# A change to a kernel

A Trainium2 kernel in Tile. Each change is traced through the code before it is run; then its result is given, and at the end why.

## The inputs

From the reference program:

~~~python
D_MODEL = 1024
BATCH = 1
SEQ = 2048
DEPTH = 2
GRID_W = 64
CTX_LEN = 256
N_MIXERS = 3
NORM_EPS = 1e-6
A_WIDTH = 2 * D_MODEL
A_CHUNK = 128
A_GROUPS = 8
B_WIDTH = 2 * D_MODEL
B_WINDOWS = (2, 4, 8, 16)
B_GROUP_W = B_WIDTH // len(B_WINDOWS)
C_HEAD_DIM = 64
C_Q_HEADS = D_MODEL // C_HEAD_DIM
C_KV_HEADS = C_Q_HEADS // 4
C_GROUP = C_Q_HEADS // C_KV_HEADS
C_QW = C_Q_HEADS * C_HEAD_DIM
C_KVW = C_KV_HEADS * C_HEAD_DIM
C_WINDOW = 128
C_BLOCK = 128
ROPE_THETA = 10000.0
kernel_name = 'hybrid_gmlp_pool_swa_prefix_dit'
_first_inputs = setup_inputs
_narrow_inputs = setup_inputs
~~~

The reference program's inputs, by name, type and shape:

~~~text
x: float32 [1, 2048, 1024]
c: float32 [1, 1024]
ctx: float32 [1, 256, 1024]
c_ctx: float32 [1024]
ada_w: float32 [2, 1024, 3072]
ada_b: float32 [2, 3072]
norm_g: float32 [2, 1024]
final_g: float32 [1024]
gmlp_w_in: float32 [1, 1024, 6144]
gmlp_vnorm_g: float32 [1, 2048]
gmlp_vnorm_b: float32 [1, 2048]
gmlp_w_s: float32 [1, 8, 128, 128]
gmlp_b_s: float32 [1, 8, 128]
gmlp_w_out: float32 [1, 2048, 1024]
pool_w_in: float32 [1, 1024, 4096]
pool_w_grp: float32 [1, 4, 512, 512]
pool_scale: float32 [1, 2048]
pool_w_out: float32 [1, 2048, 1024]
attn_w_in: float32 [0, 1024, 2560]
attn_sink: float32 [0, 16]
attn_w_out: float32 [0, 1024, 1024]
~~~

## The kernel

This version passes the check below.

~~~python
from collections import deque
from contextlib import ExitStack
from functools import partial
import numpy as np
import concourse.bass as bass
import concourse.tile as tile
from concourse import mybir
from concourse.masks import make_identity
from concourse._compat import with_exitstack
F32 = mybir.dt.float32
F32R = mybir.dt.float32r
AF = mybir.ActivationFunctionType
ALU = mybir.AluOpType
P = 128
D = 1024
L = 2048
KD = D // P
NC = 16
TB = 512
W2 = 2 * TB
WIN = (2, 4, 8, 16)
EPS = 1e-6
SMALL = (("c", KD), ("ada_b0", 24), ("ada_b1", 24), ("norm_g0", KD), ("norm_g1", KD),
         ("vn_g", NC), ("vn_b", NC), ("pool_scale", NC), ("final_g", KD))
NPAIR = 10
LAST = ((W2 - 8, 388), (W2 + 380, 388), (W2 + 768, 256))
class Stream:
    LEAD = 4
    def __init__(self):
        self.jobs, self.ready, self.loaded, self.made, self.ahead = [], {}, 0, 0, 3
    def add(self, *jobs):
        self.jobs.extend(jobs)
        return list(range(len(self.jobs) - len(jobs), len(self.jobs)))
    def make(self, n=1):
        for _ in range(n):
            while self.loaded < min(len(self.jobs), self.made + 1 + self.LEAD):
                load = self.jobs[self.loaded][0]
                if load is not None:
                    load()
                self.loaded += 1
            if self.made < len(self.jobs):
                self.ready[self.made] = self.jobs[self.made][1]()
                self.made += 1
    def get(self, i):
        self.make(max(0, i + self.ahead + 1 - self.made))
        return self.ready[i]
@with_exitstack
def hybrid_kernel(ctx: ExitStack, tc: tile.TileContext, a: dict):
    nc = tc.nc
    cst = ctx.enter_context(tc.tile_pool(name="cst", bufs=1))
    big = ctx.enter_context(tc.tile_pool(name="big", bufs=1))
    pair_pool = ctx.enter_context(tc.tile_pool(name="pair", bufs=NPAIR))
    raw_pool = ctx.enter_context(tc.tile_pool(name="raw", bufs=4))
    sp = ctx.enter_context(tc.tile_pool(name="sp", bufs=2))
    ps = ctx.enter_context(tc.tile_pool(name="ps", bufs=8, space=bass.MemoryType.PSUM))
    dram = ctx.enter_context(tc.tile_pool(name="dram", bufs=1, space=bass.MemoryType.DRAM))
    wf_d = dram.tile([8, 2, P, 2, 4, P], F32, name="wf_d")
    t_d = dram.tile([2, 8, 2, P, W2], F32, name="t_d")
    x1_d = dram.tile([KD, P, L], F32, name="x1_d")
    x2_d = dram.tile([KD, P, W2], F32, name="x2_d")
    s_d = dram.tile([NC, P, L], F32, name="s_d")
    y_d = dram.tile([NC, P, L], F32, name="y_d")
    mx_d = dram.tile([NC, P, L], F32, name="mx_d")
    gs_d = dram.tile([NC, P, L], F32, name="gs_d")
    hs_d = dram.tile([4, 4, P, TB], F32, name="hs_d")
    bt_d = dram.tile([P, L], F32, name="bt_d")
    BIG = {"A": 6, "V": 4, "Q": 2, "X": 2}
    def bigtile(tag, dtype=F32R, name="big"):
        return big.tile([P, W2 * 2], dtype, name=name, tag=tag, bufs=BIG[tag])
    wk = None
    WK = {}
    def work(tag, width=512):
        return wk.tile([P, WK[tag][0]], F32, name=tag, tag=tag, bufs=WK[tag][1])[:, 0:width]
    def bank(name="ps"):
        return ps.tile([P, 512], F32, name=name, tag="ps")
    def part(pair, *idx):
        return tuple(t[idx] for t in pair)
    every = slice(None)
    def mm3(out, w, x, first, last):
        nc.tensor.matmul(out, w[0], x[0], start=first, stop=False)
        nc.tensor.matmul(out, w[0], x[1], start=False, stop=False)
        nc.tensor.matmul(out, w[1], x[0], start=False, stop=last)
    def put(pair, src):
        nc.scalar.copy(pair[0], src)
        nc.vector.tensor_sub(pair[1], src, pair[0].bitcast(F32))
    side = deque()
    def do_side(n=1000):
        for _ in range(min(n, len(side))):
            side.popleft()()
    st = Stream()
    def st_load(dst, src):
        st.last = nc.sync.dma_start(dst, src).ins
    def load(dst, src):
        with tc.issue_after(st.last):
            nc.sync.dma_start(dst, src)
    def new_pair():
        return (pair_pool.tile([P, 512], F32R, name="whi", tag="whi"),
                pair_pool.tile([P, 512], F32R, name="wlo", tag="wlo"))
    def raw_tile():
        return raw_pool.tile([P, W2], F32, name="raw", tag="raw")
    def split(src):
        p = new_pair()
        put(p, src)
        return p
    def half_jobs(src, step=W2):
        box = []
        def load():
            box.append(raw_tile())
            for o in range(0, W2, step):
                st_load(box[0][:, o:o + step], src()[:, o:o + step])
        return (load, lambda: split(box[0][:, 0:512])), (None, lambda: split(box[0][:, 512:W2]))
    def halves(src, step=W2):
        return st.add(*half_jobs(src, step))
    ORDER = (1, 2, 4, 6, 7, 5, 3)
    def unit_jobs(q):
        m = {}
        def load():
            r1, r2 = r = [raw_tile(), raw_tile()]
            for kh in range(2):
                st_load(r[kh], q(kh))
            m["b"] = r1[:, 0:512], r1[:, 512:W2], r2[:, 0:512], r2[:, 512:W2]
        def j1():
            return split(m["b"][0])
        def j2():
            return split(m["b"][2])
        def j4():
            b11, b12, b21, b22 = m["b"]
            nc.vector.tensor_sub(b11, b12, b11)
            m["t2"] = work("t2")
            nc.vector.tensor_sub(m["t2"], b22, b11)
            nc.vector.tensor_sub(b21, b21, m["t2"])
            return split(b21)
        def j7():
            b11, b12, b21, b22 = m["b"]
            nc.vector.tensor_sub(b12, b22, b12)
            return split(b12)
        return [(load, j1), (None, j2), (None, j4), (None, lambda: split(m["t2"])), (None, j7),
                (None, lambda: split(m["b"][0])), (None, lambda: split(m["b"][3]))]
    def unit_jobs_made(m, c, q):
        src = ((q, 0, 0), (q, 1, 0), (t_d, 1, 0), (t_d, 1, 1), (t_d, 0, 1), (t_d, 0, 0), (q, 1, 1))
        jobs, box = [], []
        for i, (t, kh, nh) in enumerate(src):
            o = (i % 2) * 512
            def load(i=i, o=o, t=t, kh=kh, nh=nh):
                if i % 2 == 0:
                    box.append(raw_tile())
                src = t_d[m, c, kh] if t is t_d else q(kh)
                st_load(box[-1][:, o:o + 512], src[:, nh * 512:nh * 512 + 512])
            jobs.append((load, lambda i=i, o=o: split(box[i // 2][:, o:o + 512])))
        return jobs
    def two_units(u, g, mixed):
        n = 3 if mixed else len(ORDER)
        i = st.add(*u[:n], *g[:n], *u[n:], *g[n:])
        m = len(ORDER) + n
        return dict(zip(ORDER, i[:n] + i[2 * n:m])), dict(zip(ORDER, i[n:2 * n] + i[m:]))
    def wf(c, kh):
        return wf_d[c, kh].rearrange("p h k n -> p (h k n)")
    def half_job(src):
        box = []
        def load():
            box.append(raw_tile()[:, 0:512])
            st_load(box[0], src())
        return st.add((load, lambda: split(box[0])))[0]
    def fusion_jobs(g):
        rhs, lhs = [], [[], []]
        for kh in range(2):
            for cc in range(4):
                if kh == 0 and cc % 2 == 0:
                    rhs += halves(lambda cc=cc: a["pool_grp"][g, cc // 2], 512 if g == 0 and cc == 0 else W2)
                lhs[kh].append(half_job(lambda kh=kh, cc=cc: a["pool_wpT"][g, cc, :, kh * 512:kh * 512 + 512]))
        return rhs, lhs
    def v_jobs():
        return [[j for i in range(4) for j in halves(lambda n=n, i=i: a["g_wv"][n, i])] for n in range(4)]
    def ug_jobs():
        return [two_units(unit_jobs(lambda kh, c=c: a["g_wu"][c, kh]), unit_jobs(lambda kh, c=c: a["g_wg"][c, kh]), c == 0)
                for c in range(8)]
    def y0_job(c, b):
        box = []
        def load():
            box.append(work("s"))
            st_load(box[0], y_d[c, :, b * TB:(b + 1) * TB])
        return load, lambda: split(box[0])
    def c_jobs(y, w):
        jobs = []
        for c in range(0, NC, 2):
            h = [half_jobs(lambda c=c: w[c]) for c in (c, c + 1)]
            i = st.add(y(c), h[0][0], y(c + 1), h[1][0], h[0][1], h[1][1])
            jobs.append(((i[0], i[2]), (i[1], i[3]), (i[4], i[5])))
        return jobs
    def c0_jobs(b):
        return c_jobs(lambda c: y0_job(c, b), a["g_wo"])
    def y1_job(c, t0, n, pair):
        box = []
        def load():
            for src in (mx_d, gs_d):
                box.append(work("g", n))
                st_load(box[-1], src[c, :, t0:t0 + n])
        def make():
            mx, gs = box
            nc.vector.scalar_tensor_tensor(mx, mx, psc[:, c:c + 1], gs, ALU.mult, ALU.mult)
            p = pair()
            put(p, mx)
            return p
        return load, make
    def c1_jobs(t0, n):
        return c_jobs(lambda c: y1_job(c, t0, n, lambda: part(new_pair(), every, slice(0, n))), a["p_wo"])
    def c2_jobs(t0, n):
        held = []
        def y(c):
            def pair():
                if c % 4 == 0:
                    tag = ("V", "V", "Q", "X")[c // 4]
                    held.append((bigtile(tag), bigtile(tag)))
                return part(held[c // 4], every, slice((c % 4) * 512, (c % 4) * 512 + n))
            return st.add(y1_job(c, t0, n, pair))
        def w(c, h):
            return [half_job(lambda: a["p_wo"][c][:, h * 512:h * 512 + 512])]
        ys, ws = [], [[], []]
        for c in range(NC):
            ys += y(c)
            ws[0] += w(c, 0)
        for c in range(NC):
            ws[1] += w(c, 1)
        return ys, ws
    jf = [fusion_jobs(g) for g in range(4)]
    jv = [v_jobs() for _ in range(2)]
    jug = [ug_jobs()]
    jc0 = [c0_jobs(0)]
    jv += [v_jobs() for _ in range(2)]
    jc0.append(c0_jobs(1))
    jug.append(ug_jobs())
    jc0 += [c0_jobs(2), c0_jobs(3)]
    def pg_jobs():
        return [two_units(unit_jobs_made(0, c, partial(wf, c)),
                          unit_jobs_made(1, c, lambda kh, c=c: a["p_wg"][c, kh]), False) for c in range(8)]
    FIRST = ((0, 508), (508, 508))
    jpg = [pg_jobs()]
    jc1 = [c1_jobs(*s) for s in FIRST]
    jpg.append(pg_jobs())
    jc2 = [c2_jobs(*s) for s in LAST]
    l0_stack = ExitStack()
    wk = l0_stack.enter_context(tc.tile_pool(name="wk0", bufs=1))
    WK.update(g=(512, 9), s=(512, 4), th=(512, 2), t2=(512, 2), ra=(512, 1), x=(512, 3))
    st.ahead = 4
    st.get(0)
    smalls = cst.tile([P, sum(w for _, w in SMALL)], F32, name="smalls")
    nc.gpsimd.dma_start(smalls, a["smalls"])
    small, o = {}, 0
    for name, w in SMALL:
        small[name] = smalls[:, o:o + w]
        o += w
    c_sb, vg, vb, psc, fg = (small[n] for n in ("c", "vn_g", "vn_b", "pool_scale", "final_g"))
    ada_b = [small[f"ada_b{i}"] for i in range(2)]
    norm_g = [small[f"norm_g{i}"] for i in range(2)]
    ident = cst.tile([P, P], F32, name="ident")
    make_identity(nc, ident)
    ones = cst.tile([P, P], F32, name="ones")
    nc.gpsimd.memset(ones, 1.0)
    nhalf = cst.tile([P, 4], F32, name="nhalf")
    nc.gpsimd.memset(nhalf, -0.5)
    for t in (vg, vb, psc):
        nc.gpsimd.tensor_scalar_mul(t, t, 0.5)
    warm = bank("warm")
    for i in range(10):
        nc.tensor.matmul(warm[:, 0:P], ones, ones, start=True, stop=True)
    th8 = cst.tile([P, KD], F32, name="th8")
    nc.scalar.activation(th8, c_sb, AF.Tanh, scale=0.5)
    cond = cst.tile([P, KD], F32, name="cond")
    nc.vector.scalar_tensor_tensor(cond, th8, 1.0, c_sb, ALU.add, ALU.mult)
    nc.vector.tensor_scalar_mul(cond, cond, 0.5)
    mod = [cst.tile([P, 24], F32, name=f"mod{i}") for i in range(2)]
    acol = [cst.tile([P, KD], F32, name=f"acol{i}") for i in range(2)]
    def ahead(n, fetch, places=2):
        got = []
        def get(i):
            while len(got) < min(n, i + 1 + places):
                got.append(fetch(len(got)))
            return got[i]
        return get
    def ada_steps(i, g0, ng, raw, acc_tile):
        box = []
        cols = slice(g0 * P, (g0 + ng) * P)
        def fetch(k):
            r = raw()[:, 0:ng * P]
            load(r, a["ada_w"][i, k, :, cols])
            return r
        row = ahead(KD, fetch)
        def step(k):
            if k == 0:
                box.append(acc_tile())
            acc = box[0][:, 0:ng * P]
            r = row(k)
            if k == 0:
                nc.vector.tensor_scalar_mul(acc, r, cond[:, 0:1])
            else:
                nc.vector.scalar_tensor_tensor(acc, r, cond[:, k:k + 1], acc, ALU.mult, ALU.add)
        def last():
            acc = box[0]
            pm = bank("pm")
            for m in range(ng):
                nc.tensor.matmul(pm[:, m:m + 1], acc[:, m * P:(m + 1) * P], ones[:, 0:1], start=True, stop=True)
            s = slice(g0, g0 + ng)
            nc.vector.tensor_add(mod[i][:, s], pm[:, 0:ng], ada_b[i][:, s])
            if g0 < 16 <= g0 + ng:
                nc.vector.scalar_tensor_tensor(acol[i], mod[i][:, KD:2 * KD], 1.0, norm_g[i], ALU.add, ALU.mult)
        return [partial(row, 0)] + [partial(step, k) for k in range(KD)] + [last]
    def ada_late(i, *gs):
        return [f for g in gs for f in ada_steps(i, g, 4, lambda: work("x"), lambda: work("ra"))]
    def rsqrt(out, v, tmp):
        pw, cols = v.shape
        power = nc.gpsimd.tensor_tensor(out, v, nhalf[:pw, 0:cols], ALU.pow).ins
        nc.vector.tensor_mul(tmp, out, out)
        nc.vector.tensor_mul(tmp, tmp, v)
        nc.vector.tensor_scalar(tmp, tmp, -0.5, 1.5, ALU.mult, ALU.add)
        nc.vector.tensor_mul(out, out, tmp)
        return power
    class Rms:
        def __init__(self, n, acc, sq):
            self.n, self.acc_tag, self.sq_tag = n, acc, sq
        def square(self, x, first):
            n = self.n
            if first:
                self.acc = work(self.acc_tag, n)
                nc.scalar.activation(self.acc, x, AF.Square)
            else:
                sq = work(self.sq_tag, n)
                nc.scalar.activation(sq, x, AF.Square)
                nc.vector.tensor_add(self.acc, self.acc, sq)
        def root(self):
            n = self.n
            nt = (n + P - 1) // P
            pc = bank("pss")
            for t in range(nt):
                w = min(P, n - t * P)
                nc.tensor.matmul(pc[:w, t:t + 1], self.acc[:, t * P:t * P + w], ones[:, 0:1], start=True, stop=True)
            msq = sp.tile([P, 4], F32, name="msq")
            self.r = sp.tile([P, 4], F32, name="r0")
            tmp = sp.tile([P, 4], F32, name="r1")
            for lo_t, hi_t, w in ((0, n // P, P), (n // P, nt, n % P)):
                if hi_t > lo_t:
                    s = slice(lo_t, hi_t)
                    nc.vector.tensor_scalar(msq[:w, s], pc[:w, s], 1.0 / D, EPS, ALU.mult, ALU.add)
                    self.pow = rsqrt(self.r[:w, s], msq[:w, s], tmp[:w, s])
        def diagonals(self):
            n = self.n
            self.dg = []
            for o in range(0, n, P):
                w = min(P, n - o)
                dg = self.acc[:w, o:o + w]
                nc.vector.tensor_scalar_mul(dg, ident[:w, :w], self.r[:w, o // P:o // P + 1])
                self.dg.append(dg)
        def spread(self, keep=False):
            n = self.n
            pr = bank("pr")
            for t, dg in enumerate(self.dg):
                w = min(P, n - t * P)
                nc.tensor.matmul(pr[:, t * P:t * P + w], ones[:w, :], dg, start=True, stop=True)
            if keep:
                self.out = pr[:, 0:n]
                return
            self.out = sp.tile([P, 512], F32, name="rrow", tag="rrow", bufs=2)[:, 0:n]
            nc.scalar.copy(self.out, pr[:, 0:n])
        def steps(self, row):
            def step(d):
                self.square(row(d), d == 0)
            return [partial(step, d) for d in range(KD)] + [self.root, self.diagonals, self.spread]
    def src0(b):
        return lambda d: a["xT"][d, :, b * TB:(b + 1) * TB]
    def src1(b):
        return lambda d: x1_d[d, :, b * TB:(b + 1) * TB]
    def fetched_rms(src, n, acc, sq, wait=0):
        rms = Rms(n, acc, sq)
        def fetch(d):
            x = work(sq, n)
            load(x, src(d))
            return x
        row = ahead(KD, fetch)
        def step(d):
            x = row(d)
            if d == 0:
                rms.square(x, True)
            else:
                nc.scalar.activation(x, x, AF.Square)
                nc.vector.tensor_add(rms.acc, rms.acc, x)
        pause = [lambda: None] * wait
        return rms, ([partial(row, 0)] + [partial(step, d) for d in range(KD)] + pause
                     + [rms.root] + pause + [rms.diagonals] + pause + [rms.spread])
    QN = {"A11": ("A", 0), "A12": ("A", 0), "A22": ("A", 0), "A21": ("Q", 0),
          "S1": ("V", 0), "S3": ("V", 0), "S2": ("Q", 0), "S4": ("X", 0)}
    class Rows:
        def __init__(self, i, src, rms):
            self.i, self.src, self.rms, self.q = i, src, rms, {}
        def quarter(self, name, k):
            if name not in self.q:
                tag = QN[name][0]
                self.q[name] = (bigtile(tag, name=name), bigtile(tag, name=name))
            return part(self.q[name], every, slice(k * 512, k * 512 + 512))
        def fetch(self, half, d, tile_of):
            x = tile_of()
            load(x, self.src[half](d))
            return x
        def modulate(self, half, d, x):
            i = self.i
            nc.vector.tensor_mul(x, x, self.rms[half].out)
            nc.scalar.activation(x, x, AF.Identity, bias=mod[i][:, d:d + 1], scale=acol[i][:, d:d + 1])
        def half_steps(self, half, rows=None):
            row = rows.__getitem__ if rows is not None else ahead(KD, lambda d: self.fetch(half, d, lambda: work("g")))
            def step(d):
                x = row(d)
                self.modulate(half, d, x)
                put(self.quarter(f"A{half + 1}{d // 4 + 1}", d % 4), x)
            return [partial(row, 0)] + [partial(step, d) for d in range(KD)]
        def sum_steps(self, tile_of, quarters=()):
            xs = {}
            def fetch(k):
                if quarters:
                    xs[k] = [self.fetch(h, kh * 4 + k, tile_of) for h in range(2) for kh in range(2)]
            def mods(k):
                if not quarters:
                    xs[k] = []
                    for name in ("A11", "A12", "A21", "A22"):
                        hi, lo = self.quarter(name, k)
                        xs[k].append(tile_of())
                        nc.vector.tensor_add(xs[k][-1], hi.bitcast(F32), lo.bitcast(F32))
                    return
                if k < 3:
                    fetch(k + 1)
                for j, x in enumerate(xs[k]):
                    self.modulate(j // 2, (j % 2) * 4 + k, x)
            def one(k):
                h11, h12, h21, h22 = xs[k]
                for name, x in (("A11", h11), ("A12", h12), ("A22", h22)):
                    if name in quarters:
                        put(self.quarter(name, k), x)
                s = h22
                nc.vector.tensor_add(s, h21, h22)
                put(self.quarter("S1", k), s)
            def two(k):
                h11, h12, h21, s = xs[k]
                nc.vector.tensor_sub(s, s, h11)
                put(self.quarter("S2", k), s)
                nc.vector.tensor_sub(h21, h11, h21)
                put(self.quarter("S3", k), h21)
            def three(k):
                h11, h12, h21, s = xs[k]
                nc.vector.tensor_sub(h12, h12, s)
                put(self.quarter("S4", k), h12)
            return [partial(fetch, 0)] + [partial(f, k) for k in range(4) for f in (mods, one, two, three)]
        def early_sums(self):
            def make(k):
                x = []
                for name in ("A11", "A12", "A21", "A22"):
                    hi, lo = self.quarter(name, k)
                    x.append(work("g"))
                    nc.vector.tensor_add(x[-1], hi.bitcast(F32), lo.bitcast(F32))
                h11, h12, h21, h22 = x
                nc.vector.tensor_add(h22, h21, h22)
                nc.vector.tensor_sub(h21, h11, h21)
                nc.vector.tensor_sub(h11, h22, h11)
                nc.vector.tensor_sub(h12, h12, h11)
                for j, t in enumerate((h11, h21, h22, h12)):
                    nc.gpsimd.dma_start(hs_d[j, k], t)
            names = [(name, j, k) for j, name in enumerate(("S2", "S3", "S1", "S4")) for k in range(4)]
            def fetch(i):
                x = work("x")
                load(x, hs_d[names[i][1], names[i][2]])
                return x
            row = ahead(len(names), fetch)
            def take(i):
                x = row(i)
                put(self.quarter(names[i][0], names[i][2]), x)
            return [partial(make, k) for k in range(4)], [partial(row, 0)] + [partial(take, i) for i in range(len(names))]
        def operand(self, name):
            return [self.quarter(name, k) for k in range(4)]
    NAME = {1: "A11", 6: "S2", 2: "A12", 7: "S3", 4: "A22", 5: "S1", 3: "S4"}
    def unit(rows, idx, dest, done):
        o11, o12, o21, o22 = dest
        held = []
        def step(pn, pace=1):
            w = st.get(idx[pn])
            x = rows.operand(NAME[pn])
            b = bank("pu")
            for k in range(4):
                mm3(b, part(w, every, slice(k * P, (k + 1) * P)), x[k], k == 0, k == 3)
            if pn == 1:
                nc.scalar.copy(o12, b)
            elif pn == 2:
                nc.vector.tensor_add(o11, o12, b)
                done(0)
            elif pn == 4:
                held.append(b)
            elif pn == 6:
                nc.vector.tensor_add(o12, o12, b)
            elif pn == 7:
                nc.vector.tensor_add(o22, o12, b)
                nc.vector.tensor_add(o21, o22, held[0])
                done(2)
            elif pn == 5:
                nc.vector.tensor_add(o22, o22, b)
                nc.vector.tensor_add(o12, o12, b)
                done(3)
            else:
                nc.vector.tensor_add(o12, o12, b)
                done(1)
            do_side(pace)
        return step
    def fuse(g):
        rhs, lhs = jf[g]
        stores = []
        for kh in range(2):
            pf = [bank("pf") for _ in range(4)]
            for cc in range(4):
                x = st.get(rhs[cc])
                w = st.get(lhs[kh][cc])
                for k in range(4):
                    mm3(pf[k], part(w, every, slice(k * P, (k + 1) * P)), x, cc == 0, cc == 3)
                do_side(1 if g < 3 else 5)
            t = bigtile("QAVV"[g], F32, "fst")
            for kk in range(4):
                dst = t[:, kk * 512:kk * 512 + 512]
                nc.scalar.copy(dst, pf[kk])
                stores.append(partial(
                    nc.gpsimd.dma_start,
                    wf_d[(g % 2) * 4:(g % 2) * 4 + 4, kh, :, g // 2, kk, :].rearrange("j p n -> p j n"),
                    dst.rearrange("p (j n) -> p j n", j=4)))
        return stores
    def sum_quarters(m, c, q):
        box = []
        def fetch():
            for kh in range(2):
                for o in (0, 512):
                    box.append(work("g"))
                    load(box[-1], q(kh)[:, o:o + 512])
        def sums():
            b11, b12, b21, b22 = box
            nc.vector.tensor_sub(b11, b12, b11)
            nc.vector.tensor_sub(b12, b22, b12)
            nc.vector.tensor_sub(b22, b22, b11)
            nc.vector.tensor_sub(b21, b21, b22)
            for j in range(4):
                nc.gpsimd.dma_start(t_d[m, c, j // 2, :, (j % 2) * 512:(j % 2) * 512 + 512], box[j])
        return [fetch, sums]
    def paired(jobs):
        f = [g for t in jobs for g in t]
        return f[:1] + [g for i in range(1, len(f) - 1, 2) for g in (f[i + 1], f[i])] + f[-1:]
    xb = []
    def row_start(d):
        if d == len(xb):
            xb.append(work("g"))
            load(xb[d], src0(0)(d))
        return xb[d]
    rms0 = [Rms(TB, "ra", "x")]
    ada = ada_steps(0, 0, 16, lambda: bigtile("V", F32, "araw"), lambda: bigtile("X", F32, "aacc"))
    rs = rms0[0].steps(row_start)
    rows = Rows(0, [src0(0), src0(1)], rms0)
    rest = lambda: None
    side.extend([ada[0], rs[0], rs[1], ada[1], rs[2], rest, ada[2], rs[3], rs[4], ada[3], rs[5], rest, ada[4], rs[6], rs[7], rest, ada[5],
                 rest, ada[6], rs[8], rest, ada[7], rs[9], rest, ada[8], rs[10], ada[9]] + rows.half_steps(0, xb))
    def late(f):
        with tc.issue_after(rms0[0].pow):
            f()
    for g in range(4):
        stores = fuse(g)
        side.extend(partial(late, f) for f in stores)
    do_side()
    def spatial_steps(first):
        box = []
        def fetch():
            box.extend((bigtile("X", F32, "bt"), bigtile("X", F32, "wsT")[:, 0:W2]))
            load(box[1], a["w_sT"])
            if not first:
                load(box[0], bt_d)
        def make():
            bt, wsT = box
            bsb = raw_tile()
            load(bsb, a["b_s"].broadcast_to([P, 8 * P]))
            nc.gpsimd.tensor_scalar_mul(bsb, bsb, 0.5)
            for q in range(2):
                pw = bank("pw")
                nc.tensor.matmul(pw, ones, wsT[:, q * 512:q * 512 + 512], start=True, stop=True)
                for g in range(4 * q, 4 * q + 4):
                    for c in (2 * g, 2 * g + 1):
                        nc.vector.scalar_tensor_tensor(
                            bt[:, c * P:(c + 1) * P], pw[:, (g % 4) * P:(g % 4 + 1) * P], vb[:, c:c + 1],
                            bsb[:, g * P:(g + 1) * P], ALU.mult, ALU.add)
            nc.gpsimd.dma_start(bt_d, bt)
        return box, [fetch, make] if first else [fetch]
    def a_phase(b, rows, sgu):
        st.ahead = 2
        half = b % 2
        h = rows.operand(f"A{half + 1}1") + rows.operand(f"A{half + 1}2")
        v = [bigtile("V", F32, "v") for _ in range(4)]
        bst = [sp.tile([P, 4, 6], F32, name="bst", tag="bst", bufs=4) for _ in range(4)]
        pace = (len(side) + 13) // 14
        for n in range(4):
            for t in range(4):
                pv = bank("pv")
                for k in range(KD):
                    w = st.get(jv[b][n][k])
                    mm3(pv, part(h[k], every, slice(t * P, (t + 1) * P)), w, k == 0, k == KD - 1)
                    if t == 3 and k < 6 and n < 3:
                        st.make()
                nc.scalar.activation(v[t][:, n * 512:(n + 1) * 512], pv, AF.Gelu_apprx_tanh)
                nc.vector.bn_stats(bst[t][:, n, :], v[t][:, n * 512:(n + 1) * 512])
                if n == 3:
                    mv = sp.tile([P, 2], F32, name="mv", tag="mv", bufs=2)
                    nc.vector.bn_aggr(mv, bst[t].rearrange("p a b -> p (a b)"))
                    ve = sp.tile([P, 1], F32, name="ve", tag="ve", bufs=2)
                    nc.vector.tensor_scalar_add(ve, mv[:, 1:2], EPS)
                    rs = sp.tile([P, 1], F32, name="rs", tag="rs", bufs=2)
                    rt = sp.tile([P, 1], F32, name="rt", tag="rt", bufs=2)
                    rsqrt(rs, ve, rt)
                    sh = sp.tile([P, 1], F32, name="sh", tag="sh", bufs=2)
                    nc.vector.tensor_scalar(sh, mv[:, 0:1], rs, -1.0, ALU.mult, ALU.mult)
                    nc.vector.tensor_scalar(v[t][:, 0:W2], v[t][:, 0:W2], mv[:, 0:1], rs, ALU.subtract, ALU.mult)
                    nc.scalar.activation(v[t][:, W2:2 * W2], v[t][:, W2:2 * W2], AF.Identity, bias=sh, scale=rs)
                do_side(pace)
        do_side()
        bt, wsT = sgu
        for c0 in (0, 8):
            pb = [bank("psp") for _ in range(8)]
            for ts in ((0, 1, 2), (3,)):
                for i, p in enumerate(pb):
                    c = c0 + i
                    for t in ts:
                        nc.tensor.matmul(p[:, t * P:(t + 1) * P], v[t][:, c * P:(c + 1) * P],
                                         wsT[:, (c // 2) * P:(c // 2 + 1) * P], start=True, stop=True)
                    if ts[0] == 3:
                        s = work("g")
                        nc.vector.scalar_tensor_tensor(
                            s.rearrange("p (t m) -> p t m", t=4), p.rearrange("p (t m) -> p t m", t=4), vg[:, c:c + 1],
                            bt[:, c * P:(c + 1) * P].rearrange("p (o m) -> p o m", o=1).broadcast_to([P, 4, P]),
                            ALU.mult, ALU.add)
                        eng = nc.gpsimd if i % 2 else nc.scalar
                        eng.dma_start(s_d[c, :, b * TB:(b + 1) * TB], s)
    def b_phase0(bb, rows, pace):
        st.ahead = 4
        pos = lambda c, j: (c + 8 * (j % 2), bb * W2 + (j // 2) * TB)
        for c in range(8):
            gu = [work("g") for _ in range(4)]
            u = unit(rows, jug[bb][c][0], gu, lambda j: nc.scalar.activation(gu[j], gu[j], AF.Gelu_apprx_tanh))
            if c > 0:
                for pn in ORDER:
                    u(pn)
            gt = [work("g") for _ in range(4)]
            ss = {}
            for j in (0, 2, 3, 1):
                cc, t0 = pos(c, j)
                ss[j] = work("s")
                load(ss[j], s_d[cc, :, t0:t0 + TB])
            def gate(j):
                cc, t0 = pos(c, j)
                s, th = ss[j], work("th")
                nc.scalar.activation(th, gt[j], AF.Tanh, scale=0.5)
                nc.vector.scalar_tensor_tensor(th, th, 1.0, gt[j], ALU.add, ALU.mult)
                nc.vector.tensor_mul(s, s, gu[j])
                nc.vector.tensor_mul(s, s, th)
                nc.gpsimd.dma_start(y_d[cc, :, t0:t0 + TB], s)
            g = unit(rows, jug[bb][c][1], gt, gate)
            if c > 0:
                for pn in ORDER:
                    g(pn)
                continue
            for pns, n in ((ORDER[:3], pace), (ORDER[3:], 1)):
                for f in (u, g):
                    for pn in pns:
                        f(pn, n)
        do_side()
    def residual(d, x, po, gate, turns=True):
        g = gate[:, 16 + d:17 + d]
        if d % 2 == 0 or not turns:
            nc.vector.scalar_tensor_tensor(x, po, g, x, ALU.mult, ALU.add)
        else:
            t = work("th", x.shape[1])
            nc.scalar.activation(t, po, AF.Copy, scale=g)
            nc.vector.tensor_add(x, x, t)
    def c_phase(jobs, t0, n, x_src, gate, tag, store):
        st.ahead = 4
        po = []
        pace = (len(side) + NC - 5) // (NC - 4)
        def fetch(d):
            x = work("x" if d % 5 < 3 else tag, n)
            load(x, x_src[d, :, t0:t0 + n])
            return x
        row = ahead(KD, fetch, 4)
        for c2, (iy, *iw) in enumerate(jobs):
            for d in range(KD):
                if c2 == 0:
                    po.append(bank("po"))
                for j in range(2):
                    w, y = st.get(iw[d // 4][j]), st.get(iy[j])
                    mm3(po[d][:, 0:n], part(w, every, slice((d % 4) * P, (d % 4 + 1) * P)), y,
                        c2 + j == 0, c2 + j == NC // 2)
                if d % 4 == 3:
                    do_side(pace)
            if c2 == NC // 2 - 2:
                row(0)
        for d in range(KD):
            x = row(d)
            residual(d, x, po[d][:, 0:n], gate)
            nc.gpsimd.dma_start(store[d, :, t0:t0 + n], x)
    def c_phase0(b):
        c_phase(jc0[b], b * TB, TB, a["xT"], mod[0], "s", x1_d)
    tsum = [sum_quarters(1, c, lambda kh, c=c: a["p_wg"][c, kh]) for c in range(8)]
    tsum += [sum_quarters(0, c, partial(wf, c)) for c in range(8)]
    sgu, spatial = spatial_steps(True)
    rms, steps = fetched_rms(src0(1), TB, "ra", "x", 3)
    rms0.append(rms)
    side.extend(spatial[:1] + steps + rows.half_steps(1) + spatial[1:])
    do_side(2)
    a_phase(0, rows, sgu)
    early, sums = rows.early_sums()
    side.extend(early + ada_late(0, 16, 20))
    a_phase(1, rows, sgu)
    rms0 = []
    for b in (2, 3):
        rms, steps = fetched_rms(src0(b), TB, "ra", "x", 5)
        rms0.append(rms)
        side.extend(steps)
    side.extend(ada_late(1, 0, 4, 8))
    side.extendleft(reversed(sums))
    b_phase0(0, rows, 3)
    rows = Rows(0, [src0(2), src0(3)], rms0)
    side.extend(rows.half_steps(0) + paired(tsum[0:3]))
    c_phase0(0)
    sgu, spatial = spatial_steps(False)
    side.extend(spatial + rows.half_steps(1) + paired(tsum[3:6]))
    do_side(2)
    a_phase(2, rows, sgu)
    side.extend(paired(tsum[6:10]))
    a_phase(3, rows, sgu)
    side.extend(rows.sum_steps(lambda: work("g")) + paired(tsum[10:12]))
    c_phase0(1)
    rms1 = []
    for b in (0, 1):
        rms, steps = fetched_rms(src1(b), TB, "ra", "x", 8)
        rms1.append(rms)
        side.extend(steps)
    side.extend(ada_late(1, 12, 16, 20))
    b_phase0(1, rows, 1)
    side.extend(paired(tsum[12:16]))
    c_phase0(2)
    rows = Rows(1, [src1(0), src1(1)], rms1)
    side.extend(rows.sum_steps(lambda: work("g"), ("A11", "A12", "A22")))
    c_phase0(3)
    do_side()
    l0_stack.close()
    wk = ctx.enter_context(tc.tile_pool(name="wk1", bufs=1))
    WK.update(pc=(1048, 3), sw=(1048, 2), g=(512, 6), th=(512, 1), ra=(512, 1), x=(512, 3))
    keep = cst.tile([P, NC, 16], F32, name="keep")
    edge_l = cst.tile([P, 4, 8], F32, name="edge_l")
    edge_r = cst.tile([P, 4, 8], F32, name="edge_r")
    for i, w in enumerate(WIN):
        for t in range(w // 2):
            nc.gpsimd.memset(edge_l[:, i, t:t + 1], w / (t + w // 2))
        for t in range(w // 2 - 1):
            nc.gpsimd.memset(edge_r[:, i, t:t + 1], w / (w - 1 - t))
    def pool_steps(bb, c, pc):
        lo, no = (16, W2 - 8) if bb == 0 else (8, W2 + 8)
        gi = c // 4
        win = WIN[gi]
        box = [pc, 1, lo - win // 2 + 1, lo + no + win // 2 - 1]
        steps = []
        def add():
            cur, width, a0, a1 = box
            dst = work("sw", 1048)
            if width == 1:
                nc.vector.tensor_add(dst[:, a0:a1], cur[:, a0 - 1:a1 - 1], cur[:, a0:a1])
            else:
                hh = width // 2
                a0, a1 = a0 + hh, a1 - hh
                nc.vector.tensor_add(dst[:, a0:a1], cur[:, a0 - hh:a1 - hh], cur[:, a0 + hh:a1 + hh])
            box[:] = [dst, 2 * width, a0, a1]
        def last():
            cur = box[0]
            if bb == 0:
                nc.vector.tensor_mul(cur[:, lo:lo + win // 2], cur[:, lo:lo + win // 2], edge_l[:, gi, :win // 2])
            elif win > 2:
                e, m = lo + no, win // 2 - 1
                nc.vector.tensor_mul(cur[:, e - m:e], cur[:, e - m:e], edge_r[:, gi, :m])
            mx = cur[:, lo:lo + no]
            nc.vector.scalar_tensor_tensor(mx, mx, 1.0 / win, pc[:, lo:lo + no], ALU.mult, ALU.subtract)
            t0 = 0 if bb == 0 else W2 - 8
            nc.gpsimd.dma_start(mx_d[c, :, t0:t0 + no], mx)
        w = 1
        while w < win:
            steps.append(add)
            w *= 2
        return steps + [last]
    def b_phase1(bb, rows):
        st.ahead = 4
        for c in range(8):
            pcs = [work("pc", 1048) for _ in range(2)]
            for pc, cc in zip(pcs, (c, c + 8)):
                if bb == 0:
                    nc.gpsimd.memset(pc[:, 0:16], 0.0)
                else:
                    nc.gpsimd.tensor_copy(pc[:, 0:16], keep[:, cc, :])
                    nc.gpsimd.memset(pc[:, 1040:1048], 0.0)
            dest = [pcs[j % 2][:, 16 + (j // 2) * TB:16 + (j // 2) * TB + TB] for j in range(4)]
            def pooled(j):
                if j == 1 or j == 2:
                    i = j % 2
                    cc = c + 8 * i
                    if bb == 0:
                        nc.gpsimd.tensor_copy(keep[:, cc, :], pcs[i][:, 1024:1040])
                    side.extendleft(reversed(pool_steps(bb, cc, pcs[i])))
            u = unit(rows, jpg[bb][c][0], dest, pooled)
            for pn in ORDER:
                u(pn)
            gt = [work("g") for _ in range(4)]
            def gate(j):
                cc, t0 = c + 8 * (j % 2), bb * W2 + (j // 2) * TB
                th = work("th")
                nc.scalar.activation(th, gt[j], AF.Tanh, scale=0.5)
                nc.vector.scalar_tensor_tensor(gt[j], th, 1.0, gt[j], ALU.add, ALU.mult)
                nc.gpsimd.dma_start(gs_d[cc, :, t0:t0 + TB], gt[j])
            g = unit(rows, jpg[bb][c][1], gt, gate)
            for pn in ORDER:
                g(pn, 2)
        do_side()
    def final_out(rms, x, d, t0, n, eng):
        nc.vector.scalar_tensor_tensor(x, x, fg[:, d:d + 1], rms.out, ALU.mult, ALU.mult)
        eng.dma_start(a["out"][d, :, t0:t0 + n], x)
    b_phase1_side = []
    rms1 = []
    for b in (2, 3):
        rms, steps = fetched_rms(src1(b), TB, "ra", "x", 8)
        rms1.append(rms)
        b_phase1_side += steps
    side.extend(b_phase1_side)
    b_phase1(0, rows)
    rows = Rows(1, [src1(2), src1(3)], rms1)
    wide = []
    def half_wide():
        if not wide:
            t = work("pc", 1048)
            wide.extend((t[:, 524:524 + 512], t[:, 0:512]))
        return wide.pop()
    sums = rows.sum_steps(half_wide, ("A11", "A12", "A22"))
    side.extend(sums[:8])
    c_phase(jc1[0], *FIRST[0], x1_d, mod[1], "g", x2_d)
    side.extend(sums[8:])
    c_phase(jc1[1], *FIRST[1], x1_d, mod[1], "g", x2_d)
    def final_steps(t0, n):
        src = lambda d: x2_d[d, :, t0:t0 + n]
        rms, steps = fetched_rms(src, n, "ra", "x", 5)
        def fetch(d):
            x = work("x", n)
            load(x, src(d))
            return x
        row = ahead(KD, fetch)
        return steps + [(lambda d=d: final_out(rms, row(d), d, t0, n, nc.gpsimd)) for d in range(KD)]
    for s in FIRST:
        side.extend(final_steps(*s))
    b_phase1(1, rows)
    st.ahead = 4
    for j, (t0, n) in enumerate(LAST):
        iy, iw = jc2[j]
        tiles = [work(tag, 1048) for tag in ("pc", "pc", "pc", "sw")]
        xt = [tiles[d // 2][:, (d % 2) * n:(d % 2) * n + n] for d in range(KD)]
        rms = Rms(n, "ra", "x")
        last = j == len(LAST) - 1
        for dh in range(2):
            for d in range(4 * dh, 4 * dh + 4):
                nc.scalar.dma_start(xt[d], x1_d[d, :, t0:t0 + n])
            po = [bank("po") for _ in range(4)]
            for c in range(0, NC, 2):
                for i in range(4):
                    for cc in (c, c + 1):
                        mm3(po[i][:, 0:n], part(st.get(iw[dh][cc]), every, slice(i * P, (i + 1) * P)), st.get(iy[cc]),
                            cc == 0, cc == NC - 1)
                    if i % 2:
                        do_side(1)
            for i in range(4):
                d = 4 * dh + i
                residual(d, xt[d], po[i][:, 0:n], mod[1], not last)
                rms.square(xt[d], d == 0)
        do_side()
        engs = (nc.sync, nc.scalar) if last else (nc.gpsimd, nc.gpsimd)
        pause = [] if last else [lambda: None] * 3
        side.extend(pause + [rms.root] + pause + [rms.diagonals] + pause + [partial(rms.spread, last)]
                    + [partial(final_out, rms, xt[d], d, t0, n, engs[d % 2]) for d in range(KD)])
    do_side()
def _layouts(i):
    def cols(v):
        return v.reshape(-1, P).T
    w = i["gmlp_w_in"][0]
    pw = i["pool_w_in"][0]
    def quarters(m):
        return m.reshape(2, 4, P, 2, 8, P).transpose(4, 0, 2, 3, 1, 5).reshape(8, 2, P, W2)
    r = {
        "xT": i["x"][0].T.reshape(KD, P, L),
        "ada_w": i["ada_w"].reshape(2, KD, P, 3 * D),
        "g_wu": quarters(w[:, 0:2048]),
        "g_wv": w[:, 2048:4096].reshape(4, 2, P, 4, 512).transpose(3, 0, 2, 1, 4).reshape(4, 4, P, W2),
        "g_wg": quarters(w[:, 4096:6144]),
        "g_wo": i["gmlp_w_out"][0].reshape(NC, P, D),
        "w_sT": i["gmlp_w_s"][0].transpose(2, 0, 1).reshape(P, 8 * P),
        "b_s": i["gmlp_b_s"][0].reshape(1, 8 * P),
        "pool_wpT": pw[:, 0:2048].T.reshape(4, 4, P, W2),
        "pool_grp": i["pool_w_grp"][0].reshape(4, 2, 2, P, 512).transpose(0, 1, 3, 2, 4).reshape(4, 2, P, W2),
        "p_wg": quarters(pw[:, 2048:4096]),
        "p_wo": i["pool_w_out"][0].reshape(NC, P, D),
    }
    s = {"c": i["c"][0], "vn_g": i["gmlp_vnorm_g"][0], "vn_b": i["gmlp_vnorm_b"][0],
         "pool_scale": i["pool_scale"][0], "final_g": i["final_g"]}
    for j in range(2):
        s[f"ada_b{j}"], s[f"norm_g{j}"] = i["ada_b"][j], i["norm_g"][j]
    r["smalls"] = np.concatenate([cols(s[name]) for name, _ in SMALL], axis=1)
    return r
def kernel(**inputs):
    import numpy as _np
    import concourse.bacc as _bacc
    import concourse.tile as _tile
    from concourse import mybir as _mybir
    from concourse.bass_utils import run_bass_kernel_spmd as _run
    nc = _bacc.Bacc("TRN2", target_bir_lowering=False, num_devices=1, dynamic_dma_scratch_size=4096)
    arrays, aps = {}, {}
    for name, v in _layouts({k: _np.asarray(v) for k, v in inputs.items()}).items():
        v = _np.ascontiguousarray(v)
        arrays[f"in_{name}"] = v
        aps[name] = nc.dram_tensor(f"in_{name}", v.shape, _mybir.dt.from_np(v.dtype), kind="ExternalInput").ap()
    aps["out"] = nc.dram_tensor("out_0", (KD, P, L), F32, kind="ExternalOutput").ap()
    with _tile.TileContext(nc) as tc:
        hybrid_kernel(tc, aps)
    r = _run(nc, [arrays], core_ids=[0])
    out = r.results[0]["out_0"]
    return _np.ascontiguousarray(out.reshape(D, L).T)[None]
~~~

## The check

Each version is built for the chip and then run in the instruction-level simulator with its race detector on. The run must end, and the outputs must be finite and agree with the reference within bounds. A version can fail by a data race, a semaphore race, a deadlock, NaN or inf, wrong values, a read of memory that it has not written, or a refusal by the build. The simulator fills memory that was never written with NaN and refuses most reads of bytes that still belong to an earlier tile. Tile gives a tile its slot at its first write; tiles of one tag take their slots in the order in which the code first writes them, while other ready work may be reordered; a deadlock over slots is found when the kernel is built.

## Change 1, to the kernel above

~~~diff
--- before.py
+++ after.py
@@ -76,10 +76,10 @@
     def part(pair, *idx):
         return tuple(t[idx] for t in pair)
     every = slice(None)
-    def mm3(out, w, x, first, last):
-        nc.tensor.matmul(out, w[0], x[0], start=first, stop=False)
-        nc.tensor.matmul(out, w[0], x[1], start=False, stop=False)
-        nc.tensor.matmul(out, w[1], x[0], start=False, stop=last)
+    def mm3(out, w, x, first, last, onto=False):
+        nc.tensor.matmul(out, w[0], x[0], start=first and not onto, stop=False, skip_group_check=onto)
+        nc.tensor.matmul(out, w[0], x[1], start=False, stop=False, skip_group_check=onto)
+        nc.tensor.matmul(out, w[1], x[0], start=False, stop=last, skip_group_check=onto)
     def put(pair, src):
         nc.scalar.copy(pair[0], src)
         nc.vector.tensor_sub(pair[1], src, pair[0].bitcast(F32))
@@ -111,7 +111,7 @@
         return (load, lambda: split(box[0][:, 0:512])), (None, lambda: split(box[0][:, 512:W2]))
     def halves(src, step=W2):
         return st.add(*half_jobs(src, step))
-    ORDER = (1, 2, 4, 6, 7, 5, 3)
+    ORDER = (1, 2, 6, 5, 7, 3, 4)
     def unit_jobs(q):
         m = {}
         def load():
@@ -123,21 +123,21 @@
             return split(m["b"][0])
         def j2():
             return split(m["b"][2])
-        def j4():
+        def j6():
             b11, b12, b21, b22 = m["b"]
             nc.vector.tensor_sub(b11, b12, b11)
-            m["t2"] = work("t2")
-            nc.vector.tensor_sub(m["t2"], b22, b11)
-            nc.vector.tensor_sub(b21, b21, m["t2"])
-            return split(b21)
+            t2 = work("t2")
+            nc.vector.tensor_sub(t2, b22, b11)
+            nc.vector.tensor_sub(b21, b21, t2)
+            return split(t2)
         def j7():
             b11, b12, b21, b22 = m["b"]
             nc.vector.tensor_sub(b12, b22, b12)
             return split(b12)
-        return [(load, j1), (None, j2), (None, j4), (None, lambda: split(m["t2"])), (None, j7),
-                (None, lambda: split(m["b"][0])), (None, lambda: split(m["b"][3]))]
+        return [(load, j1), (None, j2), (None, j6), (None, lambda: split(m["b"][0])), (None, j7),
+                (None, lambda: split(m["b"][3])), (None, lambda: split(m["b"][2]))]
     def unit_jobs_made(m, c, q):
-        src = ((q, 0, 0), (q, 1, 0), (t_d, 1, 0), (t_d, 1, 1), (t_d, 0, 1), (t_d, 0, 0), (q, 1, 1))
+        src = ((q, 0, 0), (q, 1, 0), (t_d, 1, 1), (t_d, 0, 0), (t_d, 0, 1), (q, 1, 1), (t_d, 1, 0))
         jobs, box = [], []
         for i, (t, kh, nh) in enumerate(src):
             o = (i % 2) * 512
@@ -149,7 +149,7 @@
             jobs.append((load, lambda i=i, o=o: split(box[i // 2][:, o:o + 512])))
         return jobs
     def two_units(u, g, mixed):
-        n = 3 if mixed else len(ORDER)
+        n = 2 if mixed else len(ORDER)
         i = st.add(*u[:n], *g[:n], *u[n:], *g[n:])
         m = len(ORDER) + n
         return dict(zip(ORDER, i[:n] + i[2 * n:m])), dict(zip(ORDER, i[n:2 * n] + i[m:]))
@@ -458,9 +458,9 @@
                 nc.vector.tensor_sub(h21, h11, h21)
                 nc.vector.tensor_sub(h11, h22, h11)
                 nc.vector.tensor_sub(h12, h12, h11)
-                for j, t in enumerate((h11, h21, h22, h12)):
+                for j, t in enumerate((h11, h22, h21, h12)):
                     nc.gpsimd.dma_start(hs_d[j, k], t)
-            names = [(name, j, k) for j, name in enumerate(("S2", "S3", "S1", "S4")) for k in range(4)]
+            names = [(name, j, k) for j, name in enumerate(("S2", "S1", "S3", "S4")) for k in range(4)]
             def fetch(i):
                 x = work("x")
                 load(x, hs_d[names[i][1], names[i][2]])
@@ -474,34 +474,33 @@
             return [self.quarter(name, k) for k in range(4)]
     NAME = {1: "A11", 6: "S2", 2: "A12", 7: "S3", 4: "A22", 5: "S1", 3: "S4"}
     def unit(rows, idx, dest, done):
-        o11, o12, o21, o22 = dest
-        held = []
+        o11, o12, _, o22 = dest
+        banks = {}
+        home = {1: "u", 6: "u", 7: "u", 4: "u", 2: "v", 5: "w", 3: "w"}
         def step(pn, pace=1):
             w = st.get(idx[pn])
             x = rows.operand(NAME[pn])
-            b = bank("pu")
+            onto = home[pn] in banks
+            b = banks.setdefault(home[pn], None if onto else bank("pu"))
             for k in range(4):
-                mm3(b, part(w, every, slice(k * P, (k + 1) * P)), x[k], k == 0, k == 3)
+                mm3(b, part(w, every, slice(k * P, (k + 1) * P)), x[k], k == 0, k == 3, onto)
             if pn == 1:
+                nc.scalar.copy(o11, b)
+            elif pn == 2:
+                nc.vector.tensor_add(o11, o11, b)
+                done(0, o11)
+            elif pn == 6:
                 nc.scalar.copy(o12, b)
-            elif pn == 2:
-                nc.vector.tensor_add(o11, o12, b)
-                done(0)
-            elif pn == 4:
-                held.append(b)
-            elif pn == 6:
+            elif pn == 5:
+                nc.scalar.copy(o22, b)
+            elif pn == 7:
+                nc.vector.tensor_add(o22, o22, b)
+                done(3, o22)
+            elif pn == 3:
                 nc.vector.tensor_add(o12, o12, b)
-            elif pn == 7:
-                nc.vector.tensor_add(o22, o12, b)
-                nc.vector.tensor_add(o21, o22, held[0])
-                done(2)
-            elif pn == 5:
-                nc.vector.tensor_add(o22, o22, b)
-                nc.vector.tensor_add(o12, o12, b)
-                done(3)
+                done(1, o12)
             else:
-                nc.vector.tensor_add(o12, o12, b)
-                done(1)
+                done(2, b)
             do_side(pace)
         return step
     def fuse(g):
@@ -638,21 +637,21 @@
         pos = lambda c, j: (c + 8 * (j % 2), bb * W2 + (j // 2) * TB)
         for c in range(8):
             gu = [work("g") for _ in range(4)]
-            u = unit(rows, jug[bb][c][0], gu, lambda j: nc.scalar.activation(gu[j], gu[j], AF.Gelu_apprx_tanh))
+            u = unit(rows, jug[bb][c][0], gu, lambda j, o: nc.scalar.activation(gu[j], o, AF.Gelu_apprx_tanh))
             if c > 0:
                 for pn in ORDER:
                     u(pn)
-            gt = [work("g") for _ in range(4)]
+            gt = [work("g"), work("g"), None, work("g")]
             ss = {}
-            for j in (0, 2, 3, 1):
+            for j in (0, 3, 1, 2):
                 cc, t0 = pos(c, j)
                 ss[j] = work("s")
                 load(ss[j], s_d[cc, :, t0:t0 + TB])
-            def gate(j):
+            def gate(j, o):
                 cc, t0 = pos(c, j)
                 s, th = ss[j], work("th")
-                nc.scalar.activation(th, gt[j], AF.Tanh, scale=0.5)
-                nc.vector.scalar_tensor_tensor(th, th, 1.0, gt[j], ALU.add, ALU.mult)
+                nc.scalar.activation(th, o, AF.Tanh, scale=0.5)
+                nc.vector.scalar_tensor_tensor(th, th, 1.0, o, ALU.add, ALU.mult)
                 nc.vector.tensor_mul(s, s, gu[j])
                 nc.vector.tensor_mul(s, s, th)
                 nc.gpsimd.dma_start(y_d[cc, :, t0:t0 + TB], s)
@@ -661,7 +660,7 @@
                 for pn in ORDER:
                     g(pn)
                 continue
-            for pns, n in ((ORDER[:3], pace), (ORDER[3:], 1)):
+            for pns, n in ((ORDER[:2], pace), (ORDER[2:], 2 if pace > 1 else 1)):
                 for f in (u, g):
                     for pn in pns:
                         f(pn, n)
@@ -798,22 +797,25 @@
                     nc.gpsimd.tensor_copy(pc[:, 0:16], keep[:, cc, :])
                     nc.gpsimd.memset(pc[:, 1040:1048], 0.0)
             dest = [pcs[j % 2][:, 16 + (j // 2) * TB:16 + (j // 2) * TB + TB] for j in range(4)]
-            def pooled(j):
-                if j == 1 or j == 2:
-                    i = j % 2
-                    cc = c + 8 * i
-                    if bb == 0:
-                        nc.gpsimd.tensor_copy(keep[:, cc, :], pcs[i][:, 1024:1040])
-                    side.extendleft(reversed(pool_steps(bb, cc, pcs[i])))
+            def pooled(j, o):
+                if j == 2:
+                    nc.scalar.copy(dest[2], o)
+                    steps = []
+                    for i in (1, 0):
+                        cc = c + 8 * i
+                        if bb == 0:
+                            nc.gpsimd.tensor_copy(keep[:, cc, :], pcs[i][:, 1024:1040])
+                        steps += pool_steps(bb, cc, pcs[i])
+                    side.extendleft(reversed(steps))
             u = unit(rows, jpg[bb][c][0], dest, pooled)
             for pn in ORDER:
                 u(pn)
             gt = [work("g") for _ in range(4)]
-            def gate(j):
+            def gate(j, o):
                 cc, t0 = c + 8 * (j % 2), bb * W2 + (j // 2) * TB
                 th = work("th")
-                nc.scalar.activation(th, gt[j], AF.Tanh, scale=0.5)
-                nc.vector.scalar_tensor_tensor(gt[j], th, 1.0, gt[j], ALU.add, ALU.mult)
+                nc.scalar.activation(th, o, AF.Tanh, scale=0.5)
+                nc.vector.scalar_tensor_tensor(gt[j], th, 1.0, o, ALU.add, ALU.mult)
                 nc.gpsimd.dma_start(gs_d[cc, :, t0:t0 + TB], gt[j])
             g = unit(rows, jpg[bb][c][1], gt, gate)
             for pn in ORDER:
~~~

### Trace

1. The hunks, in order.
- `mm3` gains `onto`, which suppresses `start` and passes `skip_group_check`. It touches the PSUM banks of `unit`.
- `ORDER` becomes (1, 2, 6, 5, 7, 3, 4).
- `unit_jobs` is reordered, with `j6` in place of `j4`, so tag `t2` is released sooner.
- `unit_jobs_made` has its `t_d` indices reordered.
- `two_units` mixes 2 jobs instead of 3, which shifts raw-slot timing.
- `early_sums` swaps `h21`/`h22` and S1/S3 (`hs_d`).
- `unit` uses three banks u, v, w, with accumulation across products, and `done(j, o)`.
- `b_phase0` drops `gt[2]`, reorders the `ss` loads and changes paces.
- `b_phase1` moves pooling to j == 2, and `gate` reads `o`.

2. `mm3` and `unit`, algebra. Product 1 opens u with `start=True`, so u = P1 and o11 = P1. Product 2 goes in v: o11 = P1+P2. Product 6 onto u gives P1+P6, copied to o12. Product 5 opens w: o22 = P5. Product 7 onto u gives U3 = P1+P6+P7, and o22 = P5+U3. Product 3 onto w gives P5+P3, and o12 = P1+P6+P5+P3. Product 4 onto u gives U3+P4, passed as `b`. The old code had o21 = U3+P4, o22 = U3+P5 and o12 = P1+P6+P5+P3, so all four outputs agree.

3. Does accumulation resume correctly after `stop=True`? The Trainium skill's PSUM page says that `last_mm` has no effect on the bits and that a matmul without `first_mm` adds where the bit is set. `first_mm` clears only its own bank, and u, v and w are separate 2 KiB tiles. The ACT and DVE accesses in between are reads and do not change bits. u keeps its bits through four products. `None if onto else bank("pu")` makes no extra tile. The group check is what `skip_group_check=onto` addresses; its implementation is not printed.

4. Bank conflicts. After product 6, `nc.scalar.copy(o12, b)` reads u; product 7 writes the same tile, so Tile orders the pair as write after read. For product 4, `gate` reads `o` twice, once by ScalarE Tanh and once by VectorE. The second also takes `th` as input, so it follows the first. `scalar_tensor_tensor(th, th, 1.0, o, ...)` has one PSUM tensor input, which is legal.

5. Can holding u starve the 8 banks? In the mixed unit the openings are u.u, u.v, g.u, g.v, u.w, g.w: six. Side steps: the first four calls take 12, u's remaining five take 10, g's five take 10, total 32. In `b_phase0(0)` the 17 `sums` steps come first, then `fetched_rms` with 9 row steps and 5 pauses, so `rms.root` is index 31, run at the last g call. One bank is added at the end. In later units, root and spread are at least 7 steps apart and a unit runs at most 14 steps, so few side banks fall inside one lifetime. `b_phase0` drains before `c_phase` takes 8 banks.

6. Weights. `j6`: b11 = B12−B11 = T1, t2 = B22−T1 = T2, b21 = B21−T2 = T4, and it returns T2. B21 was split earlier by `j2`. The list then gives T1 (5), T3 (7), B22 (3), T4 (4), which matches ORDER. `j7` reads b22, which is still original. In `unit_jobs_made`, `sum_quarters` stores T1, T3, T4, T2 at (0,0), (0,1), (1,0), (1,1). The new source picks (1,1)=T2, (0,0)=T1, (0,1)=T3, (q,1,1)=B22, (1,0)=T4. Each matches.

7. `early_sums`. After the arithmetic h11 = S2, h22 = S1, h21 = S3, h12 = S4. The stores go as (h11, h22, h21, h12) and the names as S2, S1, S3, S4: consistent. Are they written before use in `b_phase0(0)`? Before u(6), 12 side steps have run: one fetch and 11 takes, so S2 and S1 are whole and 3 of S3 are done. u(6) adds 2, giving 13 takes; u(5) makes 15, after reading S1. u(7) reads S3, complete at 12 takes, and then makes 16. u(3) reads S4, complete. This would fail at pace 1 for the last calls (13, 14 and 15 takes before u(3)), but `2 if pace > 1 else 1` gives 2. `b_phase0(1, rows, 1)` has its sums made inside `c_phase0(1)`: 21 steps, pace 2, 16 calls.

8. Raw slots, 4. With J the first `jug` job, u's load is J and g's is now J+2, loaded when job J−2 is about to be made. Before `jug[0]`, the last `v_jobs` raw serves jobs J−2 and J−1, so g's second tile waits for splits emitted just afterwards. Is that a cycle? In `a_phase` those splits come from the `st.make()` calls at n=2, t=3, k=4 and 5; their pair slots belong to J−12 and J−11, whose last matmuls (k=4, 5 at t=3) are already emitted. Their data was loaded earlier on the sync queue.
 Before `jug[1]`, the last two raws serve (J−5, J−2) and (J−3, J−1). Both remaining splits are made in the same `st.get`; their pair slots come from the previous `c2`, already consumed. No split needs a load queued after g's, so the wait ends. Inside the mixed unit, c=1's u load (J+14) comes when J+10 is made, after u's last job J+8.

9. Tag `s`, 4 slots, at c=7. The y loads for `jc0` are issued during the last g. Their splits are made at g's positions 3 and 5. The slots free in gate order: gate(0) at position 1 and gate(3) at position 4, both emitted before. The load order (0, 3, 1, 2) matches the gates. The third y load waits on gate(1) at position 5, and its split comes later in `c_phase`. Tag `g`: 4 + 3 of 9 live, all released by c=0's gates before c=1 writes. `gt[2]` is None, but `unit` discards `dest[2]` and `gate(2, o)` gets the bank.

10. `b_phase0` gelu: `done(2, b)` writes `gu[2]` from PSUM before the g unit's `gate(2)` reads it. The others work in place on o11, o22, o12, which are `gu[0]`, `gu[3]`, `gu[1]`.

11. `b_phase1`. At j == 2, dest[0], dest[3] and dest[1] are final and `nc.scalar.copy(dest[2], o)` fills the last. The `keep` read 1024:1040 lies in dest[2] and dest[3], both written. The pooling chains now run one after another; each holds two `sw` slots, and an add reuses a slot whose reader is already emitted. The total is 6 steps (c<4) or 8 (c≥4), against 1 + 14 side calls before the next c's `pc` memsets, so the 3 `pc` slots suffice. `gate` in this phase writes `gt[2]` directly from th and the bank, and stores it after.

12. Forecast. No fault follows from the printed lines. The riskiest access is product 4's accumulation onto u after three earlier reads; `start=first and not onto` and the single tile held in `banks` close it. The earlier g load in the mixed unit comes next and has no cycle. What remains is the treatment of `skip_group_check` and the scheduler. A pass is expected.

Verdict before the run: it passes the check (chance of passing: 87 in 100).

### Result

The version passed the check. It also gave the right result on a Trainium2 chip.

## Why change 1 passed

A near version deadlocked:

~~~text
DeadlockException: Deadlock detected!
Tile pc_14852 (needed by I-14854, InstMemset from kernel.py::795) is waiting for a slot of tag 'pc' (without tag= or offset=, a tile's tag is its name) of pool 'wk1' (bufs=3); all of that tag's slots are held by pc_14531, pc_14532, pc_14851.
Tile sw_14701 (needed by I-14702, InstTensorTensor from kernel.py::771) is waiting for a slot of tag 'sw' (without tag= or offset=, a tile's tag is its name) of pool 'wk1' (bufs=2); all of that tag's slots are held by sw_14654, sw_14676.
[cut]
~~~

From that version to this one:

~~~diff
--- before.py
+++ after.py
@@ -642,5 +642,5 @@
                 for pn in ORDER:
                     u(pn)
-            gt = [work("g") for _ in range(4)]
+            gt = [work("g"), work("g"), None, work("g")]
             ss = {}
             for j in (0, 3, 1, 2):
@@ -661,5 +661,5 @@
                     g(pn)
                 continue
-            for pns, n in ((ORDER[:2], pace), (ORDER[2:], 1)):
+            for pns, n in ((ORDER[:2], pace), (ORDER[2:], 2 if pace > 1 else 1)):
                 for f in (u, g):
                     for pn in pns:
@@ -801,10 +801,11 @@
                 if j == 2:
                     nc.scalar.copy(dest[2], o)
-                if j == 1 or j == 2:
-                    i = j % 2
-                    cc = c + 8 * i
-                    if bb == 0:
-                        nc.gpsimd.tensor_copy(keep[:, cc, :], pcs[i][:, 1024:1040])
-                    side.extendleft(reversed(pool_steps(bb, cc, pcs[i])))
+                    steps = []
+                    for i in (1, 0):
+                        cc = c + 8 * i
+                        if bb == 0:
+                            nc.gpsimd.tensor_copy(keep[:, cc, :], pcs[i][:, 1024:1040])
+                        steps += pool_steps(bb, cc, pcs[i])
+                    side.extendleft(reversed(steps))
             u = unit(rows, jpg[bb][c][0], dest, pooled)
             for pn in ORDER:
~~~

The weakest place is the pooling queue in `b_phase1`, where tag `sw` has two slots (`sw=(1048, 2)`). Each `add` first writes a new `sw` tile, and that tile is freed only by the next `add` or by `last`. First writes of one tag follow code order.

The near version queued the `i = 1` chain at j == 1. The following `do_side(pace)` ran one add, whose tile needs the chain's second add to free it. At j == 2 `extendleft` put the `i = 0` chain in front. For c from 4 to 7 that chain has window 4, so its second add needs a third `sw` tile while the first chain's tile and its own first tile hold both slots. The add that would free the former comes later in `sw` order. The message shows that shape: `sw_14701` waits, held by `sw_14654` and `sw_14676`. The blocked chains likely keep the `pc` tiles alive, so the next memset waits too.

Here both chains are queued together at j == 2 by `steps += pool_steps(bb, cc, pcs[i])` and one `extendleft`, so the second chain's first write follows the first chain's `last`. The older kernel also interleaved, but its window-4 chain had issued both adds before the other chain arrived; its `last` needs no new slot.

The trace in hindsight. The forecast was right. Step 11 decided it: the chains "now run one after another; each holds two `sw` slots", and its 6 or 8 steps against 15 side steps recount correctly. Those 15 steps are run by 8 calls, not by "1 + 14 side calls", and a window-2 chain holds only one `sw` slot, so "each holds two" is an upper bound.

Step 7 is false in "13, 14 and 15 takes before u(3)": at one step per call there are 11 takes after the first four calls, then 12, 13 and 14.

Step 9 is false in "the y loads for `jc0` are issued during the last g": the first is loaded by u's last `st.get`, before the four `ss` loads. So "the third y load waits on gate(1)" fails too: gate(0), the first y split and gate(3) free enough slots.

Steps 3 and 12 left `skip_group_check` and the scheduler open; the pass settles both for this build.

To carry over. When a change moves the point at which queued work is pushed to the front of a side queue, check whether a chain already started still holds a slot that only its own later first write of that tag can free, and count the slots the inserted chain needs.
